# A change to a kernel

A Trainium2 kernel in raw Bass. Each change is traced through the code before it is run; then its result is given, and at the end why.

## The inputs

From the reference program:

~~~python
D_MODEL = 1024
BATCH = 1
SEQ = 256
DEPTH = 2
DEC_BATCH = 8
DEC_SEQ = 8
PAST_LEN = 2048
PAGE_SIZE = 128
BRANCH_W = D_MODEL
N_BRANCH = 3
D_FF = ((8 * D_MODEL // 3 + 127) // 128) * 128
CHUNK = 128
EPS = 1e-6
RET_HEADS = 8
RET_DK = BRANCH_W // RET_HEADS
RET_DV = BRANCH_W // RET_HEADS
RET_GN_EPS = 1e-5
ROPE_BASE = 10000.0
SSM_HEADDIM = 64
SSM_HEADS = BRANCH_W // SSM_HEADDIM
SSM_GROUPS = 2
SSM_STATE = 128
CONV_W = 4
CONV_DIM = BRANCH_W + 2 * SSM_GROUPS * SSM_STATE
RWKV_HEADDIM = 64
RWKV_HEADS = BRANCH_W // RWKV_HEADDIM
LORA_W = 64
LORA_A = 64
LORA_G = 128
RWKV_PROJ = 3 * BRANCH_W + LORA_W + LORA_A + LORA_G
RWKV_GN_EPS = 64e-5
N_MEM = 256
X_HEADS = 4
X_HEAD_DIM = D_MODEL // X_HEADS
RET_PROJ = 4 * BRANCH_W
SSM_PROJ = BRANCH_W + CONV_DIM + SSM_HEADS
GATE_PROJ = N_BRANCH * D_MODEL
PROJ = RET_PROJ + SSM_PROJ + RWKV_PROJ + GATE_PROJ
PROJ_SPLITS = [RET_PROJ, RET_PROJ + SSM_PROJ, RET_PROJ + SSM_PROJ + RWKV_PROJ]
~~~

The reference program's inputs, by name, type and shape:

~~~text
x_prompt: float32 [1, 256, 1024]
x_sample: float32 [8, 8, 1024]
mem_prompt: float32 [1, 256, 1024]
state_ret: float32 [2, 8, 8, 128, 128]
state_ssm: float32 [2, 8, 16, 64, 128]
state_conv: float32 [2, 8, 3, 1536]
state_rwkv: float32 [2, 8, 16, 64, 64]
state_shift: float32 [2, 8, 1, 3328]
cache_mem_k: float32 [2, 8, 256, 4, 256]
cache_mem_v: float32 [2, 8, 256, 4, 256]
ffa_norm: float32 [2, 1024]
ffa_w1: float32 [2, 1024, 2816]
ffa_w3: float32 [2, 1024, 2816]
ffa_w2: float32 [2, 2816, 1024]
mix_norm: float32 [2, 1024]
w_in: float32 [2, 1024, 13072]
ssm_conv_w: float32 [2, 4, 1536]
ssm_conv_b: float32 [2, 1536]
ssm_dt_bias: float32 [2, 16]
ssm_a_log: float32 [2, 16]
ssm_d: float32 [2, 16]
ssm_norm: float32 [2, 1024]
rwkv_mu: float32 [2, 3328]
rwkv_w0: float32 [2, 1024]
rwkv_w_w2: float32 [2, 64, 1024]
rwkv_a0: float32 [2, 1024]
rwkv_w_a2: float32 [2, 64, 1024]
rwkv_w_g2: float32 [2, 128, 1024]
rwkv_k_k: float32 [2, 1024]
rwkv_k_a: float32 [2, 1024]
rwkv_r_k: float32 [2, 16, 64]
rwkv_lnx_g: float32 [2, 1024]
rwkv_lnx_b: float32 [2, 1024]
w_branch: float32 [2, 3, 1024, 1024]
w_out: float32 [2, 1024, 1024]
xattn_norm: float32 [2, 1024]
mem_norm: float32 [2, 1024]
xattn_wq: float32 [2, 1024, 1024]
xattn_wk: float32 [2, 1024, 1024]
xattn_wv: float32 [2, 1024, 1024]
xattn_wo: float32 [2, 1024, 1024]
ffb_norm: float32 [2, 1024]
ffb_w1: float32 [2, 1024, 2816]
ffb_w3: float32 [2, 1024, 2816]
ffb_w2: float32 [2, 2816, 1024]
final_norm: float32 [1024]
~~~

## The kernel

This version passes the check below. Parts that the changes do not touch are left out, as marked.

~~~python
from contextlib import ExitStack, nullcontext
import math
import numpy as np
import concourse.bass as bass
from concourse import mybir
from concourse.alu_op_type import AluOpType as ALU
F32, F32R = mybir.dt.float32, mybir.dt.float32r
ACT = mybir.ActivationFunctionType
AX_X = mybir.AxisListType.X
P = 128
D = 1024
KT = D // P
L = 2
TP = 256
NS, SL = 8, 8
T = TP + NS * SL
DFF = 2816
FT = DFF // P
EPS, RET_EPS, RWKV_EPS = 1e-6, 1e-5, 64e-5
PAST = 2048
# ... lines 21 to 23 left out
CB = 12
RT = 26
C64 = 64
# ... lines 27 to 29 left out
RING = 4
CW = 3 + TP + NS * (3 + SL)
_at = 0
PF = {}
# ... lines 34 to 40 left out
SEGS = [("ffa13", 2 * FT), ("ffa2", FT), ("pad2", 2), ("rwkv", RT), ("pad3", 2), ("fill_rwkv", 20), ("ssm", 1 + CB), ("pad", 3),
# ... lines 42 to 44 left out
BASE = {}
_n = 0
for _s, _c in SEGS:
    BASE[_s] = _n
# ... lines 49 to 51 left out
AHEAD = 2
SPLIT = []
# ... lines 54 to 57 left out
FILLS = {"fill_rwkv": 0, "fill_ssd": 20}
FILLED = 40
STAGES = 2
RANK = {_p: _i for _i, _p in enumerate(SPLIT)}
AW = 34952
TOKQ = [0, 1, 8, 7]
SAVES = 7 + 3 * NS
# ... lines 65 to 67 left out
def constants():
# ... lines 69 to 74 left out
    pos = np.concatenate([np.arange(TP), np.tile(PAST + np.arange(SL), NS)]).astype(np.float32)
# ... lines 76 to 79 left out
    c["eps"] = np.tile([[EPS, RET_EPS, RWKV_EPS, 10 * np.log(2)]], (P, 1))
# ... lines 81 to 150 left out
    def mark(self, ins, marks, name):
        value = marks.hit(name)
        ins.then_inc(marks.sem, 1)
        self.eng.wait_ge(marks.sem, value)
# ... lines 155 to 254 left out
def build(nc, ins, outs):
    with ExitStack() as ctx:
        def sem(name):
            return ctx.enter_context(nc.semaphore(name))
        ring = ctx.enter_context(nc.sbuf_tensor("ring", [P, RING, D], F32))
        w_high = ctx.enter_context(nc.sbuf_tensor("w_high", [P, AHEAD, D], F32R))
        w_low = ctx.enter_context(nc.sbuf_tensor("w_low", [P, AHEAD, D], F32R))
        in_high = ctx.enter_context(nc.sbuf_tensor("in_high", [P, KT, T], F32R))
        in_low = ctx.enter_context(nc.sbuf_tensor("in_low", [P, KT, T], F32R))
        const = ctx.enter_context(nc.sbuf_tensor("const", [P, NCONST], F32))
        stage = ctx.enter_context(nc.sbuf_tensor("stage", [P, STAGES, T], F32))
        par = ctx.enter_context(nc.sbuf_tensor("par", [P, NPF], F32))
        omu = ctx.enter_context(nc.sbuf_tensor("omu", [P, RT], F32))
        one_less = ctx.enter_context(nc.sbuf_tensor("one_less_k_a", [P, KT], F32))
        arena_at = (nc.sbuf_base + 31) // 32 * 32
        arena = ctx.enter_context(nc.sbuf_tensor("arena", [P, AW], F32))
        pendt = ctx.enter_context(nc.sbuf_tensor("chunk_decay", [P, KT * (NCH + NS)], F32))
        gp = ctx.enter_context(nc.psum_tensor("gemm_banks", [P, RING, 512], F32))
# ... lines 273 to 276 left out
        def spans(v):
            return [flat(v)[:, a:b] for a, b in SPANS]
        def sum_spans():
            return [mp[:].rearrange("p a b -> p (a b)"), gp[:, 0, :]]
# ... lines 281 to 289 left out
        def split(v, *dims):
            if len(dims) < 2:
                return v
            names = "abcdef"[:len(dims)]
            return v.rearrange(f"p ({' '.join(names)}) -> p {' '.join(names)}", **dict(zip(names, dims)))
        def K(name, lo=0, hi=P):
            a, n = CONST[name]
            return const[lo:hi, a:a + n]
        def PR(name, i=0, parts=P):
            a, _ = PF[name]
            if isinstance(i, int):
                return par[0:parts, a + i:a + i + 1]
            return par[0:parts, bass.ds(i + a, 1)]
# ... lines 303 to 310 left out
        rc = Region(AW - KT * T)(KT, T)
        X0 = AW - 2 * KT * T
        x = Region(X0)(KT, T)
        R = Region(0, X0)
# ... lines 315 to 320 left out
        FF_END = R.at
        R = Region(0, X0)
        merged = R(KT, T)
# ... lines 324 to 330 stand in the diff
        aq, ao, xsq = R(KT, T), R(KT, T), R(KT, T)
        mroot, minv, xroot, xinv = R(NMEM), R(NMEM), R(T), R(T)
# ... lines 333 to 335 left out
        R = Region(6 * KT * T + KT * NMEM, X0)
# ... lines 337 to 340 left out
        R = Region()
        mixed = R(RT, T)
        S = split(flat(mixed)[:, 24 * T:24 * T + KT * C64], KT, C64)
        AR = R(KT, NCH + 1, 2, C64)
        assert R.at >= FF_END
        Bt = R(KT, T)
# ... lines 347 to 355 left out
        LW, Aa, E, E3 = [r0(KT, T) for _ in range(4)]
# ... lines 357 to 361 left out
        rw_g = rc
        pend, pends = split(pendt[:, 0:KT * NCH], KT, NCH), split(pendt[:, KT * NCH:], KT, NS)
        rr, kk_, vv = mixed[:, 0:8], mixed[:, 8:16], mixed[:, 16:24]
        wdad, gd = mixed[:, 24], mixed[:, 25]
        hsrc, hsize = {"rw": Bt}, {"rw": C64, "ret": P}
# ... lines 367 to 371 left out
        R = Region(0, AW - KT * T)
# ... lines 373 to 397 left out
        R = Region(AW - KT * T - CB * (NS + 1) * 3, AW - KT * T)
        conv_s = R(CB, NS, 3)
        R = Region(0, AW - KT * T)
# ... lines 401 to 414 left out
        hsq = split(flat(qkvg)[:, 0:KT * T], KT, T)
        hroot = split(flat(qkvg)[:, KT * T:2 * KT * T], KT, T)
        chunk_done, psum_free = sem("chunk_done"), sem("psum_free")
        w_here = [sem(f"weights_here{s}") for s in range(RING)]
        weights_high, weights_split, high_used = sem("weights_high"), sem("weights_split"), sem("high_used")
        gated, own_act, own_dve = sem("gated"), sem("own_act"), sem("own_dve")
# ... lines 421 to 423 left out
        rw_saved = sem("rw_saved")
        fill_stored = [sem(f"fill_stored{s}") for s in range(STAGES)]
# ... lines 426 to 432 stand in the diff
            eng.sem_inc(waits_taken, 1)
        squared, first_squares, layer_sums = sem("squared"), sem("first_squares"), sem("layer_sums")
        final_root, final_inv, final_done = (sem(f"final_{n}") for n in ("root", "inv", "done"))
# ... lines 436 to 438 left out
        def marks(name, items):
            m = Marks(sem(name), items)
            all_marks.append(m)
            return m
# ... lines 443 to 447 left out
        lora_mm, lora_act = marks("lora_products", list(range(KT))), marks("lora_sigmoids", ["in"] + list(range(KT)))
        pre_v = marks("prep_vector", ["c", ("kkmax", 0), ("kkmax", 1), "rk", "mixed", "bonus", "done"])
        pre_a = marks("prep_scalar", [("squares", 0), ("squares", 1), "e", "e3", "norms"])
        pre_p = marks("prep_sums", [("kkss", 0), ("kkss", 1), "rks"])
        rw = {e: marks(f"rwkv_{n}", rwkv_steps(e)) for e, n in (("P", "products"), ("V", "vector"), ("A", "copies"))}
# ... lines 453 to 465 stand in the diff
        evacuated = {s: RING + BASE[s] + c for s, c in SEGS}
        def splits(eng, split_chunk, start, count, work, unit=RING, step=1, at_=0):
            def turn(i, c, whole):
                for d in range(step):
                    if d == at_:
                        work(i, c)
                    if whole or start + c + AHEAD + d in RANK:
                        split_chunk(i, unit, start + c + AHEAD + d)
            n = (count - AHEAD) // unit
            if n > 0:
                with eng.Fori(0, n) if n > 1 else nullcontext(0) as i:
                    for c in range(0, unit, step):
# ... lines 478 to 483 stand in the diff
            if not isinstance(i, int):
                eng.wait_ge(chunk_done, i * unit + (pos - AHEAD + 1))
            elif RANK[pos] >= AHEAD:
                eng.wait_ge(chunk_done, SPLIT[RANK[pos] - AHEAD] + 1)
        block = ctx.enter_context(nc.Block())
        @block.sync
        def _(sp):
            sp.dma_start(x, ins["x"]).then_inc(x_here, 16)
            sp.dma_start(const[:], ins["const"]).then_inc(x_here, 16)
            def load(layer, slot, src, at, wait):
                if wait is not None:
                    sp.wait_ge(chunk_done, wait)
                n = src.shape[-1]
                sp.dma_start(ring[:, slot, 0:n], src[layer, at]).then_inc(w_here[slot], 16)
            def store(i, pos):
                sp.wait_ge(psum_free, RING + pos + 1)
                sp.dma_start(outs["fill"][:, i], stage[:, i % STAGES]).then_inc(fill_stored[i % STAGES], 16)
            with sp.Fori(0, L) as layer:
                at8 = at2 = 0
                filled = []
                for name, count in SEGS:
                    src, at0 = (ins["w2"], at2) if name in ("ffa2", "ffb2") else (ins["w"], at8)
                    b = BASE[name]
                    if name in RAW:
                        for c in range(b, b + count):
                            sp.wait_ge(chunk_done, c - RING + 1)
                            sp.sem_inc(w_here[c % RING], 16)
                        continue
                    done = 0
                    if b == 0:
                        for c in range(RING):
                            load(layer, c, src, c, None)
                        done = RING
# ... lines 517 to 545 left out
        def _(pool):
# ... lines 547 to 549 left out
            def weights(i, unit, pos):
                slot = RANK[pos] % AHEAD
                pool.wait_ge(weights_high, i * unit + (RANK[pos] + 1))
                low_free(pool, i, unit, pos)
                nc.gpsimd.tensor_tensor(w_low[:, slot], ring[:, pos % RING, 0:D], w_high[:, slot].bitcast(F32),
                                        ALU.subtract).then_inc(weights_split, 1)
# ... lines 556 to 558 left out
            def fill(seg, start, end):
                for c in range(start, end):
                    weights(0, RING, BASE[seg] + c)
            with pool.Fori(0, L) as l:
# ... lines 563 to 582 left out
                for b in SAMPLES:
                    pool.dma_start(sample_state(b), ins["rwkv"][l, b]).then_inc(dma["rwkv_states_here"][0], 16)
                pool.wait_ge(rw["V"].sem, rw["V"].value[("updated", KT - 1)])
# ... lines 586 to 595 left out
                pool.wait_ge(hn_v.sem, hn_v.value[("rw", "done")])
                pool.dma_start(z, outs["fill"][:, 0:KT]).then_inc(dma["z_back"][0], 16)
                for b in SAMPLES:
                    pool.dma_start(ssS[:, b], ins["ssm"][l, b]).then_inc(dma["ssd_states_here"][0], 16)
# ... lines 600 to 607 left out
                for t, b in enumerate(IN_PAIRS):
                    if t == NS // 2:
                        pool.wait_ge(ss["V"].sem, ss["V"].value["done"])
                        pool.dma_start(outs["ssd"], rb).then_inc(dma["ssd_stored"][0], 16)
# ... lines 612 to 616 left out
                pool.dma_start(qkvg[:, 16:32], outs["fill"][:, KT:3 * KT]).then_inc(dma["vg_back"][0], 16)
                pool.dma_start(rtab, ins["rettab"]).then_inc(dma["rettab_here"][0], 16)
                for b in SAMPLES:
                    pool.dma_start(Sr[:, b], ins["ret"][l, b]).then_inc(dma["ret_states_here"][0], 16)
                pool.wait_ge(rt["V"].sem, rt["V"].value[(1, 1, "out")])
                n += save(outs["p_ret"][l], Sp)
                for b in SAMPLES:
                    b = b // 2 + 4 * (b % 2)
                    pool.wait_ge(rt["V"].sem, rt["V"].value[("update", b % 4)])
# ... lines 626 to 635 stand in the diff
                pool.dma_start(x, outs["x"]).then_inc(dma["x_back"][0], 16)
                pool.dma_start(mem, ins["mem"]).then_inc(dma["mem_here"][0], 16)
                def load_kv(b):
                    pool.dma_start(kc[b % 4], ins["kc"][l, b]).then_inc(dma[f"kv_here{b % 4}"][0], 16)
                    pool.dma_start(vc[b % 4], ins["vc"][l, b]).then_inc(dma[f"kv_here{b % 4}"][0], 16)
                pool.wait_ge(psum_free, evacuated["rwkv_out"])
                load_kv(0)
                load_kv(1)
                pool.wait_ge(psum_free, evacuated["memk"])
                n += save(outs["mk"][l], kT)
                pool.wait_ge(psum_free, evacuated["memv"])
# ... lines 647 to 650 left out
                pool.wait_ge(at["P"].sem, at["P"].value[("v", 1)])
                load_kv(3)
                for b in SAMPLES[4:]:
                    pool.wait_ge(at["P"].sem, at["P"].value[("o", 8 + b - 4)])
# ... lines 655 to 659 left out
            pool.dma_start(outs["y"], h).then_inc(final_out, 16)
            pool.wait_ge(final_out, 16)
        @block.tensor
        def _(pe):
            mm, tr = nc.tensor.matmul, nc.tensor.transpose
            def projection(seg, n=T, tag=None):
                b, count = BASE[seg], dict(SEGS)[seg]
                def chunk(s, c, first):
                    pe.wait_ge(weights_high, c + (RANK[b] + 1))
                    pe.wait_ge(psum_free, c + (b + 1))
                    slot, dst = (RANK[b] + s) % AHEAD, gp[:, s, 0:n]
                    w = lambda k: slice(k * P, (k + 1) * P)
                    if first is True and tag:
# ... lines 673 to 676 left out
                        pe.wait_ge(weights_split, c + (RANK[b] + 1))
# ... lines 678 to 725 left out
            def fill(seg, count):
                for c in range(filled[seg], filled[seg] + count):
                    pos = BASE[seg] + c
                    pe.wait_ge(weights_high, RANK[pos] + 1)
                    if seg == "fill_ssd":
                        pe.wait_ge(psum_free, RING + pos)
                    elif c < 2:
                        pe.wait_ge(psum_free, RING + BASE["rwkv"] + RT - 2)
                    else:
                        pe.wait_ge(psum_free, RING + pos - 1)
                    slot, dst = RANK[pos] % AHEAD, fill_bank(seg, c)
                    for k in range(KT):
                        w = slice(k * P, (k + 1) * P)
                        mm(dst, w_high[:, slot, w], in_high[:, k], start=(k == 0), stop=False)
                        mm(dst, w_high[:, slot, w], in_low[:, k], start=False, stop=False)
                    pe.wait_ge(weights_split, RANK[pos] + 1)
                    for k in range(KT):
                        w = slice(k * P, (k + 1) * P)
                        ins_ = mm(dst, w_low[:, slot, w], in_high[:, k], start=False, stop=(k == KT - 1))
                        if k == 0:
                            ins_.then_inc(high_used, 1)
                    ins_.then_inc(chunk_done, 1)
                filled[seg] += count
            def fill_evacuated(seg):
                pe.wait_ge(psum_free, RING + BASE[seg] + filled[seg])
            def second_ff(seg):
                b, g0 = BASE[seg], gate_base[seg]
                for c in range(FT):
                    pe.wait_ge(weights_high, RANK[b] + c + 1)
                    slot = (RANK[b] + c) % AHEAD
                    here = [(j, *divmod(c * KT + j, FT)) for j in range(KT)]
                    for j, i, k in here:
# ... lines 758 to 761 left out
                        dst, w = gp[:, i % RING, 0:T], slice(j * P, (j + 1) * P)
# ... lines 763 to 765 left out
                    for j, i, k in here:
                        dst, w = gp[:, i % RING, 0:T], slice(j * P, (j + 1) * P)
                        ins_ = mm(dst, w_low[:, slot, w], act_high[:, k], start=False, stop=(k == FT - 1))
                        if j == 0:
                            ins_.then_inc(high_used, 1)
                    ins_.then_inc(chunk_done, 3 if c == FT - 1 and seg == "ffa2" else 1)
# ... lines 772 to 775 left out
            def sums(marks_, name, table, src, n=T, waits=(), at_=0):
# ... lines 777 to 782 left out
            def norm(tag, sq, n=T):
                sums(n_sum, tag, K("ones"), lambda k: sq[:, k, :], n, [(n_sq.sem, n_sq.value[tag])],
# ... lines 785 to 788 left out
            def need(m, name):
                pe.wait_ge(m.sem, m.value[name])
# ... lines 791 to 800 left out
            def key_norms(half):
# ... lines 802 to 806 left out
                for q in range(4):
                    ins_ = mm(bank(q)[:, 0:T], K("bones"), E3[:, 4 * half + q], start=True, stop=True)
                hit(ins_, pre_p, ("kkss", half))
            def tile_sums(marks_, name, table, src):
# ... lines 811 to 822 stand in the diff
                need(pre_v, "mixed")
                tile_sums(pre_p, "rks", K("bones"), E3)
                fill("fill_rwkv", PREP_FILLS - 2)
                need(pre_v, "done")
                V, A, M = rw["V"], rw["A"], rw["P"]
# ... lines 828 to 915 left out
                    hit(mm(st, Btokbd[:, p], SAx[:, p % 2].rearrange("p a b -> p (a b)"), start=False, stop=True),
                        M, ("update", p))
# ... lines 918 to 924 stand in the diff
                    c0, n = TBS[tb]
                    tc = slice(c0, c0 + n)
# ... lines 927 to 1042 left out
            def retention():
# ... lines 1044 to 1108 left out
                for j in range(4):
                    need(V, ("only", j))
                    need(V, (2, 1, "out") if j < 2 else ("update", j - 2))
                    for hd in range(8):
                        for h in range(2):
                            rows = slice(32 * h, 32 * h + 32)
                            ins_ = mm(bank((4, 0)[j % 2] + 2 * h + hd // 4)[:, (hd % 4) * P:(hd % 4 + 1) * P],
                                      ktok[rows, j % 2, hd * P:(hd + 1) * P], vtk[rows, 2, hd * P:(hd + 1) * P],
                                      start=True, stop=True, tile_position=(32 * h, 0))
# ... lines 1118 to 1124 stand in the diff
                def run(name, u):
                    if name == "v":
# ... lines 1127 to 1179 left out
                for name, u in att_steps("P"):
# ... lines 1181 to 1187 left out
            with pe.Fori(0, L) as layer:
                projection("ffa13", tag="ffa")
                pe.wait_ge(psum_free, evacuated["ffa13"])
                second_ff("ffa2")
                projection("rwkv", tag="mix")
                rwkv()
                projection("ssm")
                pe.wait_ge(psum_free, evacuated["ssm"])
                pe.sem_inc(chunk_done, 3)
# ... lines 1197 to 1203 stand in the diff
                norm("mem", msq, NMEM)
                projection("out", tag="out")
                projection("memk", NMEM, "mem")
                norm("xattn", xsq)
                projection("memv", NMEM)
# ... lines 1209 to 1212 left out
                pe.wait_ge(psum_free, evacuated["ffb13"])
# ... lines 1214 to 1216 left out
        def _(act_):
            A_ = Engine(act_, own_act)
            f = nc.scalar.activation
            def need(m, name):
                act_.wait_ge(m.sem, m.value[name])
# ... lines 1222 to 1224 left out
            def weights(i, unit, pos):
                s, slot = pos % RING, RANK[pos] % AHEAD
                act_.wait_ge(w_here[s], i * (16 * unit // RING) + 16 * (pos // RING + 1))
                if RANK[pos] >= AHEAD:
                    act_.wait_ge(high_used, i * unit + (RANK[pos] - AHEAD + 1))
                f(w_high[:, slot], ring[:, s, 0:D], ACT.Copy).then_inc(weights_high, 1)
# ... lines 1231 to 1233 left out
            def stream(seg, work=lambda i, c: None, step=1):
                splits(act_, weights, BASE[seg], dict(SEGS)[seg], work, RING, step)
            def high_parts(tag, src, full=None):
                if tag != "ffa":
                    act_.wait_ge(chunk_done, BASE[PAIRS[tag]])
# ... lines 1239 to 1243 left out
            def norm(tag):
                nc.scalar.preload_act_table_set("natural_log_exp_and_others")
                if tag == "ffa":
                    act_.wait_ge(layer_sums, layer + 1)
# ... lines 1248 to 1279 left out
            def fill(seg, count):
                for c in range(filled[seg], filled[seg] + count):
                    i, pos = FILLS[seg] + c, BASE[seg] + c
                    act_.wait_ge(chunk_done, pos + 1)
                    if i >= STAGES:
                        act_.wait_ge(fill_stored[i % STAGES], 16 * (i // STAGES))
                    f(stage[:, i % STAGES], fill_bank(seg, c), ACT.Copy).then_inc(psum_free, 1)
                    weights(0, RING, pos + AHEAD)
                filled[seg] += count
            def rwkv_columns():
                b = BASE["rwkv"]
                nc.scalar.preload_act_table_set("sigmoid_and_others")
                def gates(i):
# ... lines 1293 to 1297 left out
                def keys(i):
                    act_.wait_ge(psum_free, RING + b + 3 + i)
# ... lines 1300 to 1302 left out
                for c in range(RT):
                    if c == 2:
                        act_.wait_ge(psum_free, RING + b + 2)
# ... lines 1306 to 1316 left out
                    if c == 17:
                        A_.mark(f(LW, LW, ACT.Exp, scale=math.exp(-0.5)), pre_a, "e3")
                        nc.scalar.preload_act_table_set("natural_log")
                    if c == 19:
                        need(pre_v, ("kkmax", 1))
                        A_(f(E3, E3, ACT.Ln, scale=float(1 << 20)))
                    if c == 20:
# ... lines 1324 to 1341 stand in the diff
                act_.wait_ge(blocks_zeroed, 1)
                V, A, M = rw["V"], rw["A"], rw["P"]
                for c in range(NCH + 1):
                    tc = slice(c * C64, (c + 1) * C64)
                    def halves(dst, src, g, marked=None, scale=1.0):
# ... lines 1347 to 1361 left out
                    for g in GROUPS:
# ... lines 1363 to 1366 left out
                        if c < NCH:
                            A_(f(Ktok[:, gs], kt, ACT.Copy))
                            A_.mark(f(Btok[:, gs], bt, ACT.Copy, scale=-1.0), A, (c, "tokens", g))
# ... lines 1370 to 1376 stand in the diff
                silus_at = {4: (0,), 5: (1, 2), 6: (3,), **{c: (c - 2,) for c in range(7, 13)}, 13: (11,)}
                silus_at[6] = (3, 4)
# ... lines 1379 to 1382 left out
                act_.wait_ge(rw_saved, 1)
# ... lines 1384 to 1387 left out
                for c in range(1 + CB):
                    if AHEAD <= c < 1 + CB - AHEAD:
                        weights(0, RING, b + c + AHEAD)
                    act_.wait_ge(chunk_done, b + c + 1)
                    here = gp[:, (b + c) % RING]
                    if c == 0:
                        f(dts[0:16, 1], here[0:16, 0:T], ACT.Identity, bias=PR("dt_bias", 0, 16)).then_inc(psum_free, 1)
                    else:
                        i = c - 1
                        if i >= 4:
                            act_.wait_ge(cv_a.sem, cv_a.value[i - 4])
# ... lines 1399 to 1415 left out
                act_.wait_ge(psum_free, evacuated["ssm"])
# ... lines 1417 to 1447 left out
            def retention():
                V, A, M = rt["V"], rt["A"], rt["P"]
                arrived(act_, layer, "vg_back")
                act_.wait_ge(psum_free, evacuated["ret"])
                A_.mark(f(qkvg[:, 24:32], qkvg[:, 24:32], ACT.Silu), A, "silu")
                for tb, (c0, n) in enumerate(TBS):
# ... lines 1454 to 1469 stand in the diff
                    if name == "v":
                        need(M, ("v", u))
                        A_(f(vtok[:, u, 0:512], bank(0)[:, 0:512], ACT.Copy))
                        A_.mark(f(vtok[:, u, 512:1024], bank(1)[:, 0:512], ACT.Copy), A, ("v", u))
# ... lines 1474 to 1485 left out
            act_.wait_ge(x_here, 32)
            for part in PARTS:
                f(nsq[:, 2 * part:2 * part + 2], x[:, 2 * part:2 * part + 2], ACT.Square).then_inc(first_squares, 1)
            with act_.Fori(0, L) as layer:
# ... lines 1490 to 1498 left out
                ssd()
# ... lines 1500 to 1507 stand in the diff
                arrived(act_, layer, "gates_back")
                gate(1)
                stream("ssd_out")
                gate(2)
# ... lines 1512 to 1515 left out
                act_.wait_ge(psum_free, evacuated["rwkv_out"])
# ... lines 1517 to 1521 left out
                act_.wait_ge(psum_free, evacuated["out"])
# ... lines 1523 to 1539 left out
                act_.wait_ge(psum_free, evacuated["ffb2"])
                layer_end(act_, layer)
                A_.n = 0
            act_.wait_ge(layer_sums, L + 1)
            f(nroot, mp[:, 0, 0:T], ACT.Ln, bias=K("eps")[:, 0:1], scale=1.0 / D).then_inc(final_root, 1)
            act_.wait_ge(final_root, 1)
            f(ninv, nroot, ACT.Exp, scale=-0.5).then_inc(final_inv, 1)
        @block.vector
        def _(dve):
            V_ = Engine(dve, own_dve)
            tt, ts, stt = nc.vector.tensor_tensor, nc.vector.tensor_scalar, nc.vector.scalar_tensor_tensor
            copy = nc.vector.tensor_copy
            def need(m, name):
                dve.wait_ge(m.sem, m.value[name])
# ... lines 1554 to 1561 left out
            def weights(i, unit, pos):
                slot = RANK[pos] % AHEAD
                dve.wait_ge(weights_high, i * unit + (RANK[pos] + 1))
                low_free(dve, i, unit, pos)
                tt(w_low[:, slot], ring[:, pos % RING, 0:D], w_high[:, slot].bitcast(F32), ALU.subtract).then_inc(weights_split, 1)
# ... lines 1567 to 1616 left out
            def second_ff(seg):
                b = BASE[seg]
                V_.restart()
                for c in range(FT):
                    if c + AHEAD < FT:
                        weights(0, RING, b + c + AHEAD)
                    for i in range(KT):
                        if (FT * i + FT - 1) // KT == c:
                            dve.wait_ge(chunk_done, b + c + 1)
                            rest = 0 if i < KT - 1 else FT - 2 * KT + (2 if seg == "ffa2" else 0)
                            into_x(0.5)(i % RING, i).then_inc(psum_free, 2 + rest)
                dve.wait_ge(psum_free, evacuated[seg])
# ... lines 1629 to 1632 left out
            def rotate(s, i):
                cur, dst, swapped = gp[:, s, 0:T], qkvg[:, i, :], turned[:, s % 2]
# ... lines 1635 to 1638 left out
            def mix_tokens(s, i):
                dst, mu, om = mixed[:, i, :], PR("mu", i), omu[:, i:i + 1]
# ... lines 1641 to 1647 left out
            def rwkv_columns():
                b = BASE["rwkv"]
                V_.restart()
                for c in range(RT):
                    dve.wait_ge(chunk_done, b + c + 1)
                    mix_tokens((b + c) % RING, ORDER[c]).then_inc(psum_free, 3 if c == RT - 1 else 1)
                    if 0 <= c - 1 - LORA_AFTER < KT:
                        i = c - 1 - LORA_AFTER
                        need(lora_act, i)
                        ins_ = nc.vector.tensor_tensor_scan(LW[:, i], K("reset64"), LW[:, i], 0.0, ALU.mult, ALU.add)
                        V_(ins_) if i < KT - 1 else V_.mark(ins_, pre_v, "c")
                    prepare_rwkv(c)
# ... lines 1660 to 1672 stand in the diff
                    half = (c - 16) // 2
                    need(pre_p, ("kkss", half))
                    V_.mark(ts(E3[:, 4 * half:4 * half + 4], mp[:, 0:4, 0:T], 1e-24, None, ALU.max), pre_v, ("kkmax", half))
# ... lines 1676 to 1703 left out
                if c == RT - 1:
                    V_.mark(tt(Bt, Bt, Aa, ALU.mult), pre_v, "mixed")
                    need(pre_p, "rks")
                    V_(tt(r0_, b0, v0, ALU.mult))
                    V_.mark(tt(r1_, b1, v1, ALU.mult), pre_v, "bonus")
                    arrived(dve, layer, "x_stored")
                    arrived(dve, layer, "shift_stored")
# ... lines 1711 to 1716 stand in the diff
                    pre = "s_" if c == NCH else ""
                    lv = levels_of(c)
# ... lines 1719 to 1773 left out
                for p in range(KT):
                    need(M, ("update", p))
                    sp_ = AR[:, p, 0:NCH].rearrange("p a b c -> p (a b) c")
                    V_(tt(sp_, sp_, bank(1 + 4 * (p % 2)).rearrange("p (a b) -> p a b", b=C64), ALU.add))
# ... lines 1778 to 1788 stand in the diff
                here_s, d_s = in_samples(here), in_samples(d)
                V_(stt(d_s[:, :, 0:3], here_s[:, :, 0:3], w(0), edge[:, i], ALU.mult, ALU.add))
                for s in (1, 2, 3):
                    V_(stt(d_s[:, :, s:SL], here_s[:, :, 0:SL - s], w(s), d_s[:, :, s:SL], ALU.mult, ALU.add))
# ... lines 1793 to 1796 left out
            def edges():
# ... lines 1798 to 1803 left out
                bias = par[:, PF["conv_b"][0]:PF["conv_b"][0] + CB]
                V_(tt(edge, edge, each(each(bias, NS), 3), ALU.add))
            def ssm_columns():
# ... lines 1807 to 1812 left out
                dve.wait_ge(psum_free, RING + BASE["ssm"] + 1)
# ... lines 1814 to 1931 left out
            def retention():
# ... lines 1933 to 1998 left out
                for j in range(4):
# ... lines 2000 to 2002 left out
                    for h in range(2):
                        s2 = Sr[:, j + 4 * h].rearrange("p a b -> p (a b)").rearrange("p (a b) -> p a b", b=512)
                        ins_ = tt(s2, s2, (gp, mp)[j % 2][:, 2 * h:2 * h + 2, :], ALU.add)
# ... lines 2006 to 2021 stand in the diff
                V, A, M = at["V"], at["A"], at["P"]
# ... lines 2023 to 2049 left out
            with dve.Fori(0, L) as layer:
# ... lines 2051 to 2066 left out
                dve.wait_ge(psum_free, evacuated["ssm"])
                dve.sem_inc(psum_free, 3)
                ssd()
                dve.wait_ge(weights_split, RANK[BASE["ret"]] + AHEAD)
# ... lines 2071 to 2081 stand in the diff
                arrived(dve, layer, "x_back")
                evacuate("out", into_x(1.0))
# ... lines 2084 to 2109 left out
def kernel(**inputs):
# ... lines 2111 to 2128 left out
    for name in ("ffa_norm", "mix_norm", "xattn_norm", "ffb_norm", "mem_norm", "ssm_norm", "k_k", "k_a", "r_k",
                 "lnx_g", "lnx_b", "w0", "a0", "mu", "conv_w", "conv_b", "final_norm", "ssm_d"):
        a, n = PF[name]
        src = {"final_norm": lambda: np.tile(g["final_norm"][None], (L, 1)),
# ... lines 2133 to 2162 left out
    ins = {k[3:]: nc.dram_tensor(k, v.shape, F32, kind="ExternalInput").ap() for k, v in arrays.items()}
    outs = {k: nc.dram_tensor("out_" + k, v, F32, kind="ExternalOutput").ap() for k, v in shapes.items()}
# ... lines 2165 to 2168 left out
    rw = lambda a: t_(a.reshape(*a.shape[:-3], 2, 64, KT, C64), *range(a.ndim - 3), a.ndim - 1, a.ndim - 3, a.ndim,
# ... lines 2170 to 2180 left out
~~~

## The check

Each version is built for the chip and then run in the instruction-level simulator with its race detector on. The run must end, and the outputs must be finite and agree with the reference within bounds. A version can fail by a data race, a semaphore race, a deadlock, NaN or inf, wrong values, a read of memory that it has not written, or a refusal by the build. The simulator fills memory that was never written with NaN and refuses most reads of bytes that still belong to an earlier tile.

## Change 1, to the kernel above

~~~diff
--- before.py
+++ after.py
@@ -324,7 +324,9 @@
         gtmp = R(2, T)
         R = Region(2 * KT * T, X0)
         ra = R(KT, T)
-        gates = R(3, KT, T)
+        gates_at = R.at
+        gates = [split(arena[:, gates_at + j * KT * T:gates_at + (j + 1) * KT * T], KT, T) for j in (1, 2, 0)]
+        R(3, KT, T)
         mem = R(KT, NMEM)
         msq = R(KT, NMEM)
         R = Region(0, 6 * KT * T)
@@ -426,7 +428,7 @@
         dma = {n: (sem(n), 16 * c) for n, c in
                [("par_here", 1), ("shift_here", 1), ("conv_here", 1), ("lora_here", 1), ("rwkv_states_here", NS), ("ssd_states_here", NS),
                 ("ret_states_here", NS), ("rettab_here", 1), ("mem_here", 1), *((f"kv_here{s}", NS // 2) for s in range(4)),
-                ("shift_stored", 1), ("x_stored", 1), ("x_back", 1), ("ssd_stored", 1), ("ssd_back", 1), ("z_back", 1), ("vg_back", 1), ("gates_back", 1), ("stored", SAVES)]}
+                ("shift_stored", 1), ("x_stored", 1), ("x_back", 1), ("ssd_stored", 1), ("ssd_back", 1), ("z_back", 1), ("vg_back", 1), ("gates_back", 2), ("stored", SAVES)]}
         def arrived(eng, layer, name, count=None):
             s, whole = dma[name]
             eng.wait_ge(s, layer * whole + (whole if count is None else 16 * count))
@@ -453,13 +455,13 @@
         hn = ["rw", "ret"]
         hn_p = marks("headnorm_sums", [(t, k) for t in hn for k in ("mean", "var")])
         hn_a = marks("headnorm_scalar", [(t, k) for t in hn for k in ("sq", "root")])
-        hn_v = marks("headnorm_vector", [(t, k) for t in hn for k in ("centred", "done")])
+        hn_v = marks("headnorm_vector", [("rw", "centred"), ("rw", "tail"), ("rw", "done"), ("ret", "centred"), ("ret", "done")])
         cv_v = marks("conv_filtered", list(range(CB)))
         cv_first = marks("conv_first_tap", list(range(CB)))
         cv_a = marks("conv_silu", list(range(CB)))
         ss = {e: marks(f"ssd_{n}", ssd_steps(e)) for e, n in (("P", "products"), ("V", "vector"), ("A", "scalar"))}
         rt = {e: marks(f"ret_{n}", ret_steps(e)) for e, n in (("P", "products"), ("V", "vector"), ("A", "scalar"))}
-        gate_open = marks("gate_sigmoids", [1, 2])
+        gate_open = marks("gate_sigmoids", [0, 1, 2])
         at = {e: marks(f"att_{n}", att_steps(e)) for e, n in (("P", "products"), ("V", "vector"), ("A", "scalar"))}
         layer_sems = ([chunk_done, psum_free, weights_high, weights_split, high_used, gated, acts_high, acts_low, squared, own_act, own_dve] + w_here + [blocks_zeroed, rw_saved] + fill_stored
                       + [m.sem for m in all_marks])
@@ -478,6 +480,8 @@
                         turn(i, c, True)
             for c in range(max(n, 0) * unit, count, step):
                 turn(0, c, False)
+        def gate_bank(c):
+            return gp[:, 1 + c % 3, 0:T]
         def fill_bank(seg, c):
             return gp[:, RING - 1 if seg == "fill_ssd" else RING - 2 + c % 2, 0:T]
         def low_free(eng, i, unit, pos):
@@ -626,10 +630,10 @@
                     n += save(outs["s_ret"][l, b], Sr[:, b])
                 for s in range(STAGES):
                     pool.wait_ge(fill_stored[s], 16 * (FILLED // STAGES))
-                pool.dma_start(gates[:, 1:3].rearrange("p a b t -> p (a b) t"),
-                               outs["fill"][:, 3 * KT:5 * KT]).then_inc(dma["gates_back"][0], 16)
+                pool.dma_start(gates[1], outs["fill"][:, 3 * KT:4 * KT]).then_inc(dma["gates_back"][0], 16)
                 arrived(pool, l, "stored", n)
                 pool.wait_ge(hn_v.sem, hn_v.value[("ret", "done")])
+                pool.dma_start(gates[2], outs["fill"][:, 4 * KT:5 * KT]).then_inc(dma["gates_back"][0], 16)
                 arrived(pool, l, "ssd_stored")
                 arrived(pool, l, "x_stored")
                 pool.dma_start(rb_back, outs["ssd"]).then_inc(dma["ssd_back"][0], 16)
@@ -811,12 +815,33 @@
                 for k in range(5):
                     ins_ = mm(bank(k), table, flat(src)[:, 512 * k:512 * k + 512], start=True, stop=True)
                 hit(ins_, marks_, name)
+            def gate_chunks(start, end):
+                for c in range(start, end):
+                    pos = BASE["gates"] + c
+                    pe.wait_ge(weights_high, RANK[pos] + 1)
+                    pe.wait_ge(psum_free, RING + (pos - 2 if c >= 3 else BASE["gates"]))
+                    slot, dst = RANK[pos] % AHEAD, gate_bank(c)
+                    for k in range(KT):
+                        w = slice(k * P, (k + 1) * P)
+                        mm(dst, w_high[:, slot, w], in_high[:, k], start=(k == 0), stop=False)
+                        mm(dst, w_high[:, slot, w], in_low[:, k], start=False, stop=False)
+                    pe.wait_ge(weights_split, RANK[pos] + 1)
+                    for k in range(KT):
+                        w = slice(k * P, (k + 1) * P)
+                        ins_ = mm(dst, w_low[:, slot, w], in_high[:, k], start=False, stop=(k == KT - 1))
+                        if k == 0:
+                            ins_.then_inc(high_used, 1)
+                    ins_.then_inc(chunk_done, 1)
             def headnorm(tag, src, sq, table):
                 tile_sums(hn_p, (tag, "mean"), K(table), src)
                 if tag == "rw":
                     fill("fill_rwkv", 1)
+                else:
+                    gate_chunks(0, 3)
                 need(hn_a, (tag, "sq"))
                 tile_sums(hn_p, (tag, "var"), K(table), sq)
+                if tag == "ret":
+                    gate_chunks(3, KT)
             def rwkv():
                 fill("fill_rwkv", 2)
                 need(pre_v, "rk")
@@ -918,7 +943,7 @@
                 need(V, ("updated", KT - 1))
                 headnorm("rw", Bt, E, "bones")
                 fill("fill_rwkv", 4)
-                need(hn_a, ("rw", "root"))
+                need(hn_v, ("rw", "tail"))
             def ssd():
                 V, A, M = ss["V"], ss["A"], ss["P"]
                 def turn(tb):
@@ -1118,7 +1143,6 @@
                     hit(ins_, M, ("update", j))
                 need(V, ("update", 3))
                 headnorm("ret", ra, hsq, "ones")
-                need(hn_a, ("ret", "root"))
             def attention():
                 V, A, M = at["V"], at["A"], at["P"]
                 pe.wait_ge(psum_free, evacuated["xq"])
@@ -1197,7 +1221,6 @@
                 ssd()
                 projection("ret")
                 retention()
-                projection("gates")
                 projection("ret_out", tag="ret")
                 projection("ssd_out", tag="ssd")
                 projection("rwkv_out", tag="rwkv")
@@ -1324,18 +1347,41 @@
                         nc.scalar.preload_act_table_set("exp_and_others")
                         A_.mark(f(E3, E3, ACT.Exp, bias=K("eps")[:, 3:4], scale=-0.5), pre_a, "norms")
                     weights(0, RING, SPLIT[RANK[b] + c + AHEAD])
-            def headnorm(tag, sq, root, eps):
-                need(hn_v, (tag, "centred"))
-                A_.mark(f(sq, hsrc[tag], ACT.Square), hn_a, (tag, "sq"))
+            def gate_weights(c):
+                weights(0, RING, BASE["gates"] + c)
+            def gate_copy(c):
+                act_.wait_ge(chunk_done, BASE["gates"] + c + 1)
+                f(gates[0][:, c], gate_bank(c), ACT.Copy).then_inc(psum_free, 1)
+            def rw_headnorm(sq, root, eps):
+                need(hn_v, ("rw", "centred"))
+                A_.mark(f(sq, hsrc["rw"], ACT.Square), hn_a, ("rw", "sq"))
                 nc.scalar.preload_act_table_set("natural_log_exp_and_others")
-                if tag == "rw":
-                    fill("fill_rwkv", 1)
-                need(hn_p, (tag, "var"))
+                fill("fill_rwkv", 1)
+                need(hn_p, ("rw", "var"))
+                (b0, b1), (r0_, r1_) = sum_spans(), spans(root)
+                A_(f(r0_, b0, ACT.Ln, bias=eps, scale=1.0 / hsize["rw"]))
+                A_(f(r1_, b1, ACT.Ln, bias=eps, scale=1.0 / hsize["rw"]))
+                A_(f(b0, r0_, ACT.Exp, scale=-0.5))
+                A_.mark(f(b1, r1_, ACT.Exp, scale=-0.5), hn_a, ("rw", "root"))
+                fill("fill_rwkv", 4)
+            def ret_headnorm(sq, root, eps):
+                gate_weights(2)
+                need(hn_v, ("ret", "centred"))
+                A_.mark(f(sq, hsrc["ret"], ACT.Square), hn_a, ("ret", "sq"))
+                nc.scalar.preload_act_table_set("natural_log_exp_and_others")
+                for c in range(3):
+                    gate_copy(c)
+                    if c < 2:
+                        gate_weights(c + 3)
+                need(hn_p, ("ret", "var"))
                 for dst, src in zip(spans(root), sum_spans()):
-                    A_(f(dst, src, ACT.Ln, bias=eps, scale=1.0 / hsize[tag]))
-                A_.mark(f(root, root, ACT.Exp, scale=-0.5), hn_a, (tag, "root"))
-                if tag == "rw":
-                    fill("fill_rwkv", 4)
+                    A_(f(dst, src, ACT.Ln, bias=eps, scale=1.0 / hsize["ret"]))
+                gate_weights(5)
+                A_.mark(f(root, root, ACT.Exp, scale=-0.5), hn_a, ("ret", "root"))
+                for c in range(3, KT):
+                    gate_copy(c)
+                    if c + 3 < KT + AHEAD:
+                        gate_weights(c + 3)
             def rwkv():
                 fill("fill_rwkv", PREP_FILLS - 4)
                 need(pre_v, "done")
@@ -1370,7 +1416,7 @@
                         else:
                             halves(Ktokbd, kt, g)
                             halves(Btokbd, bt, g, (c, "tokens", g), scale=-1.0)
-                headnorm("rw", E, E3, K("eps")[:, 2:3])
+                rw_headnorm(E, E3, K("eps")[:, 2:3])
             def ssm_columns():
                 V, A = ss["V"], ss["A"]
                 b = BASE["ssm"]
@@ -1454,16 +1500,9 @@
                     need(M, ("tr", tb))
                     A_(f(vtk[0:n, tb, 0:512], bank(6)[0:n, 0:512], ACT.Copy))
                     A_.mark(f(vtk[0:n, tb, 512:1024], bank(7)[0:n, 0:512], ACT.Copy), A, ("tr", tb))
-                headnorm("ret", hsq, hroot, K("eps")[:, 1:2])
-            def merge_gates():
-                b = BASE["gates"]
-                flat_gates = gates.rearrange("p a b t -> p (a b) t")
-                def sigmoid(i, c):
-                    act_.wait_ge(chunk_done, i * RING + (b + c + 1))
-                    f(flat_gates[:, i * RING + c, :], gp[:, c % RING, 0:T], ACT.Sigmoid).then_inc(psum_free, 1)
-                stream("gates", sigmoid)
+                ret_headnorm(hsq, hroot, K("eps")[:, 1:2])
             def gate(j):
-                A_.mark(f(gates[:, j], gates[:, j], ACT.Sigmoid), gate_open, j)
+                A_.mark(f(gates[j], gates[j], ACT.Sigmoid), gate_open, j)
             def attention():
                 V, A, M = at["V"], at["A"], at["P"]
                 for name, u in att_steps("A"):
@@ -1500,8 +1539,8 @@
                 stream("ret")
                 retention()
                 need(hn_v, ("ret", "done"))
-                merge_gates()
                 high_parts("ret", ra)
+                gate(0)
                 stream("ret_out")
                 arrived(act_, layer, "ssd_back")
                 high_parts("ssd", rb_back)
@@ -1660,13 +1699,11 @@
                 dve.wait_ge(psum_free, RING + b + RT + 2)
             def chunks64(v):
                 return v.rearrange("p a (c t) -> p a c t", t=C64)
-            def headnorm(tag, src, root, n):
+            def centre(tag, src, n):
                 need(hn_p, (tag, "mean"))
                 (b0, b1), (v0, v1) = sum_spans(), spans(src)
                 V_(stt(v0, b0, -1.0 / n, v0, ALU.mult, ALU.add))
                 V_.mark(stt(v1, b1, -1.0 / n, v1, ALU.mult, ALU.add), hn_v, (tag, "centred"))
-                need(hn_a, (tag, "root"))
-                V_(tt(src, src, root, ALU.mult))
             def prepare_rwkv(c):
                 (b0, b1), (r0_, r1_), (v0, v1) = sum_spans(), spans(rr), spans(vv)
                 if c in (16, 18):
@@ -1711,6 +1748,10 @@
             def rwkv():
                 V, A, M = rw["V"], rw["A"], rw["P"]
                 V_.mark(nc.vector.memset(S, 0.0), pre_v, "done")
+                for i in range(KT):
+                    V_(stt(rr[:, i], rr[:, i], PR("lnx_b", i), rw_g[:, i], ALU.add, ALU.mult))
+                for i in range(KT):
+                    V_(ts(rw_g[:, i], rw_g[:, i], PR("lnx_g", i), None, ALU.mult))
                 dve.wait_ge(blocks_zeroed, 1)
                 for c in range(NCH + 1):
                     tc = slice(c * C64, (c + 1) * C64)
@@ -1778,11 +1819,14 @@
                     V_.mark(tt(sp_, sp_, each(pends[:, p], C64), ALU.mult), V, ("updated", p))
                     if p + 2 < KT:
                         only(p + 2)
-                headnorm("rw", Bt, E3, C64)
-                for i in range(KT):
-                    V_(ts(Bt[:, i], Bt[:, i], PR("lnx_g", i), PR("lnx_b", i), ALU.mult, ALU.add))
-                V_(tt(Bt, Bt, rr, ALU.add))
-                V_.mark(tt(rc, Bt, rw_g, ALU.mult), hn_v, ("rw", "done"))
+                centre("rw", Bt, C64)
+                need(hn_a, ("rw", "sq"))
+                V_(tt(LW, Bt, rw_g, ALU.mult))
+                need(hn_a, ("rw", "root"))
+                (b0, b1), (v0, v1) = sum_spans(), spans(LW)
+                V_.mark(tt(v1, b1, v1, ALU.mult), hn_v, ("rw", "tail"))
+                V_(tt(v0, b0, v0, ALU.mult))
+                V_.mark(tt(rc, LW, rr, ALU.add), hn_v, ("rw", "done"))
             def convolve(i):
                 need(cv_first, i)
                 here, d, w = gp[:, (BASE["ssm"] + 1 + i) % RING], filtered[:, i % 4], lambda s: PR("conv_w", (3 - s) * CB + i)
@@ -2006,16 +2050,21 @@
                         V_(ins_) if h == 0 else V_.mark(ins_, V, ("update", j))
                     if j + 2 < 4:
                         only(j + 2)
-                headnorm("ret", ra, hroot, P)
+                centre("ret", ra, P)
+                low = lambda c: weights(0, RING, BASE["gates"] + c)
+                for c in range(2, 6):
+                    low(c)
+                need(hn_a, ("ret", "root"))
+                V_(tt(ra, ra, hroot, ALU.mult))
+                low(6)
                 V_.mark(tt(ra, ra, qkvg[:, 24:32], ALU.mult), hn_v, ("ret", "done"))
-            def gate_weights():
-                splits(dve, weights, BASE["gates"], KT, lambda i, c: None)
-                dve.wait_ge(psum_free, evacuated["gates"])
+                for c in range(7, KT + AHEAD):
+                    low(c)
             def merge_branch(j):
                 def product(s, i):
                     if j == 0:
-                        return tt(merged[:, i, :], gates[:, j, i, :], gp[:, s, 0:T], ALU.mult)
-                    V_(tt(gtmp[:, s % 2], gates[:, j, i, :], gp[:, s, 0:T], ALU.mult))
+                        return tt(merged[:, i, :], gates[j][:, i, :], gp[:, s, 0:T], ALU.mult)
+                    V_(tt(gtmp[:, s % 2], gates[j][:, i, :], gp[:, s, 0:T], ALU.mult))
                     return tt(merged[:, i, :], merged[:, i, :], gtmp[:, s % 2], ALU.add)
                 return product
             def attention():
@@ -2071,11 +2120,9 @@
                 evacuate("ret", rotate)
                 arrived(dve, layer, "ssd_stored")
                 retention()
-                gate_weights()
                 for j, (tag, name, src) in enumerate((("ret", "ret_out", ra), ("ssd", "ssd_out", rb_back), ("rwkv", "rwkv_out", rc))):
                     low_parts(tag, src)
-                    if j:
-                        need(gate_open, j)
+                    need(gate_open, j)
                     evacuate(name, merge_branch(j))
                 low_parts("out", merged)
                 normed("mem", mem, mem, minv)
~~~

### Trace

1. Hunks in order.
 - `gates` becomes a list over offsets (1, 2, 0).
 - `gates_back` goes from 1 to 2 DMAs.
 - `hn_v` gains ("rw","tail"), and `gate_open` gains 0.
 - `gate_bank` uses gp banks 1..3.
 - Pool splits the gates load in two.
 - PE runs gate chunks inside the ret headnorm. The rw exit waits on "tail", the ret exit loses its "root" wait, and `projection("gates")` goes.
 - ACT gets `gate_copy`, `rw_headnorm` and `ret_headnorm`. `merge_gates` becomes `gate(0)`.
 - DVE folds lnx and the gate early, writes LW, interleaves `low(c)`, and drops `gate_weights` with its wait on `evacuated["gates"]`.

2. Arena offsets. KT*T = 2560, `ra` is at 5120..7680, and `gates_at` = 7680. So gates[2] is 7680..10240, gates[0] is 10240..12800 and gates[1] is 12800..15360. The old DMA filled 10240..15360 after rt V ("update", 3). gates[1] keeps that position. gates[0] is written by ACT after `chunk_done` of a PE chunk that follows `need(V, ("update", 3))`. gates[2] waits for ("ret","done"), which ends the read of `qkvg[:, 24:32]`. The left-out layout of `qkvg` would confirm the overlap, but the order is safe either way.

3. `gates_back`: two DMAs add 32 and `arrived` waits for layer*32+32. No partial count is used. Columns 3KT..4KT go to gates[1] and 4KT..5KT to gates[2], as before.

4. Marks. `hn_v` hits are centred, tail, done, then ret centred, done. `gate_open` hits are 0, 1, 2. Both follow their lists.

5. Algebra of rw. Old: (Bt·root·g + b + rr)·rw_g. New: rr = (rr+b)·rw_g, rw_g = rw_g·g, LW = Bt·rw_g, times root, plus rr. These are equal. The writer of `rw_g` and later users of LW's bytes stand in left-out lines, so nothing is concluded there.

6. rw PSUM. `sum_spans` is mp plus gp bank 0. ACT writes Exp back into them in fp32, which is legal. DVE multiplies bank 0 first and marks "tail". PE then starts ssm at gp bank 0, while DVE still reads only mp. Fill chunks use banks 2 and 3. Each DVE product has one PSUM input. This closes with `need(hn_v, ("rw", "tail"))`.

7. Does the interleave deadlock? Weights 0 and 1 come from the ret stream.
 - PE: mean, gate 0, gate 1. Gate 2 needs weights_high 2, from ACT `gate_weights(2)`, which needs high_used of chunk 0. It is met.
 - DVE: centre, then low(2..5). low(5) needs chunk_done of gate 3 and ACT weight 5.
 - ACT weight 5 comes after the Ln and needs high_used of gate 3, which needs split 3. It is met.
 - Middle: weight 6 needs high_used of chunk 4. low(6) precedes "done", and PE chunk 6 needs copy 3.
 - Last: `gate_weights(9)` follows copy 6 and needs chunk 7's high_used, which needs copy 4 and split 7. low(7) follows ("ret","done"), which needs only the root and low(6).
 No cycle appears.

8. Gate banks. Chunk c uses bank 1+c%3. For c >= 3 the wait is RING+pos-2, which is chunk c-3 evacuated, so reuse inside the segment is right. Mean and variance use mp and bank 0, apart from banks 1..3.

9. Handover to `ret_out`. Gate 5 lies in bank 3, gate 6 in bank 1, gate 7 in bank 2. `pe.wait_ge(psum_free, c + (b + 1))` with ret_out directly after gates gives: chunk 0 (bank 0) needs gate 4 evacuated, chunk 1 (bank 1) needs gate 5, chunk 2 (bank 2) needs gate 6. So the count does not cover bank 1's reader, copy 6, nor bank 2's, copy 7. Other paths: `weights_high` for ret_out chunk 1 comes from `gate_weights(9)`, issued after copy 6 on ACT. ACT's `high_parts("ret", ra)` follows copy 7, but PE's wait for it is in left-out lines. Both rest on a later ACT completion standing for an earlier one. The Trainium skill's PSUM page calls ScalarE's queue strict FIFO; this makes the collision unlikely in time, without a direct wait on copies 6 and 7.

10. `psum_free` from two engines. ACT adds for gates and DVE adds for ret_out. The removed `dve.wait_ge(psum_free, evacuated["gates"])` ordered them. Now `need(gate_open, j)` with j = 0 does, through `gate(0)` issued after copy 7. This again relies on ACT's completion order.

11. Who orders `gate(0)` after the copies? The writer is `f(gates[0][:, c], gate_bank(c), ACT.Copy).then_inc(psum_free, 1)`, without `A_`. The reader is `A_.mark(f(gates[0], gates[0], ACT.Sigmoid), gate_open, 0)`, which reads and rewrites all eight slices. Waits on ACT after copy 7:
 - `need(hn_v, ("ret", "done"))`, which DVE reaches without copy 7;
 - `act_.wait_ge(chunk_done, BASE[PAIRS[tag]])`, a PE count met before copy 7 starts.
 No printed line makes ACT wait for `psum_free` of its own copies. The old DVE read of this buffer was protected by exactly the wait that is gone.

12. Is a same-engine wait needed? The kernel waits elsewhere for its own results: `f(nroot, ...).then_inc(final_root, 1)` is followed by `act_.wait_ge(final_root, 1)` before `ninv`, and `act_.wait_ge(psum_free, evacuated["ssm"])` follows the dts write that raises `psum_free`. The Trainium skill's VectorE page warns that a same-engine read after write needs a semaphore, and measured a ScalarE accumulator output read stale too. The activations of `high_parts` stand between, so on silicon the data would probably land, but an issue distance is not an ordering edge. Lines 1239 to 1243 are left out and could hold an own-engine wait; the printed part shows none.

13. Forecast. Arithmetic, counts and progress hold. The earliest fault is the unordered read after write on gates[0], between the ACT copies (the last certainly) and `gate(0)`, with the bank 1 and 2 handover as a second exposure. The race detector is expected to report a data race. A pass remains possible if the unseen lines of `high_parts` contain a wait on ACT's own work.

Verdict before the run: it fails with a data race (chance of passing: 45 in 100).

### Result

The version passed the check. It also gave the right result on a Trainium2 chip.

## Why change 1 passed

A near version failed with a data race:

~~~text
PsumBankConflict: PSUM bank conflict (core 0): PE WRITE(gemm_banks) and the earlier DVE READ(gemm_banks) both use PSUM bank 0, partitions 0-31, and nothing orders them: the earlier instruction is DVE instruction #623 and engine PE is only synchronized with DVE instructions through #620.
Prior Instruction I-13551 : DVE TensorTensor wait:S[own_dve]>=297 out=[dt.float32@arena_set+21120:[[34952, 128], [1, 512]]] in=[dt.float32@gemm_banks_set:[[2048, 128], [1, 512]], dt.float32@arena_set+21120:[[34952, 128], [1, 512]]] op=AluOpType.mult  update:S[own_dve]++1
[cut]
~~~

From that version to this one:

~~~diff
--- before.py
+++ after.py
@@ -456,5 +456,5 @@
         hn_p = marks("headnorm_sums", [(t, k) for t in hn for k in ("mean", "var")])
         hn_a = marks("headnorm_scalar", [(t, k) for t in hn for k in ("sq", "root")])
-        hn_v = marks("headnorm_vector", [(t, k) for t in hn for k in ("centred", "done")])
+        hn_v = marks("headnorm_vector", [("rw", "centred"), ("rw", "tail"), ("rw", "done"), ("ret", "centred"), ("ret", "done")])
         cv_v = marks("conv_filtered", list(range(CB)))
         cv_first = marks("conv_first_tap", list(range(CB)))
@@ -944,5 +944,5 @@
                 headnorm("rw", Bt, E, "bones")
                 fill("fill_rwkv", 4)
-                need(hn_a, ("rw", "root"))
+                need(hn_v, ("rw", "tail"))
             def ssd():
                 V, A, M = ss["V"], ss["A"], ss["P"]
@@ -1825,6 +1825,6 @@
                 need(hn_a, ("rw", "root"))
                 (b0, b1), (v0, v1) = sum_spans(), spans(LW)
+                V_.mark(tt(v1, b1, v1, ALU.mult), hn_v, ("rw", "tail"))
                 V_(tt(v0, b0, v0, ALU.mult))
-                V_(tt(v1, b1, v1, ALU.mult))
                 V_.mark(tt(rc, LW, rr, ALU.add), hn_v, ("rw", "done"))
             def convolve(i):
~~~

The place most easily broken is PSUM bank 0 at the end of the rw headnorm. ACT now leaves the inverse roots in PSUM (`f(b1, r1_, ACT.Exp, scale=-0.5)`), so DVE reads `gp[:, 0, :]` after ("rw","root"). PE's next work is `projection("ssm")`, whose first product goes to `gp[:, s, 0:n]` with s = 0.

The passing version has DVE multiply `b1`, which is bank 0, first and hit ("rw","tail"), and PE waits `need(hn_v, ("rw", "tail"))`. The later `tt(v0, b0, ...)` reads only `mp`.

The near version waited for `need(hn_a, ("rw", "root"))`, which proves ACT's writes but not DVE's reads. Its message shows exactly that: a multiply of 512 columns of `gemm_banks` in bank 0, DVE #623, with PE synchronized only through #620. It is the unmarked `V_(tt(v1, b1, v1, ALU.mult))`; PE's write is likely the first ssm product. In the kernel before the change, DVE multiplied by a root in SBUF, so ("rw","root") was enough.

The rule, nothing unordered between two engines in one bank and quadrant, comes from the message and the PSUM skill page. `psum_free` could not help, since these DVE reads do not increment it.

The trace in hindsight. Step 6 found the real risk and its closing line. Step 13 went wrong: step 11's "No printed line makes ACT wait", which is true of the printed lines, was turned into the forecast, though step 12 conceded the body of `high_parts` was unseen. The run reports no race there; what orders copies 5 to 7 before `gate(0)` is not printed.

Step 9's second exposure is absent. For bank 2 it overlooked `pe.wait_ge(weights_high, c + (RANK[b] + 1))`: ret_out chunk 2 needs a weight from `stream("ret_out")`, issued after copy 7. Bank 1 is covered by weight 9, after copy 6. ScalarE is strict FIFO by the skill page, and the message counts "through #620", so a later completion covers earlier ones.

Step 2 erred: gates[1] moved from 10240 to 12800.

No step checked the removed `need(hn_a, ("ret", "root"))`. ACT's Ln read of bank 0 precedes `gate_weights(5)`, which PE's chunk 5 awaits.

To carry over. When a result that another engine consumes moves from SBUF into a PSUM bank, the bank's next writer must wait for the new reader, not for the producer. Before calling a bank handover open, check every semaphore the writer waits on, the weight counts included.
